# A change to a kernel

A Trainium2 kernel in Tile. Each change is traced through the code before it is run; then its result is given, and at the end why.

## The inputs

From the reference program:

~~~python
D_MODEL = 1024
BATCH = 1
SEQ = 1024
DEPTH = 2
NORM_EPS = 1e-5
N_EVEN = (DEPTH + 1) // 2
N_ODD = DEPTH // 2
POOL_WINDOWS = (2, 4, 8, 16)
N_POOL_GROUPS = len(POOL_WINDOWS)
POOL_WIDTH = D_MODEL
POOL_GC = POOL_WIDTH // N_POOL_GROUPS
CONV_WIDTH = D_MODEL
CONV_K = 3
EVEN_WIDTH = POOL_WIDTH + CONV_WIDTH
EVEN_IN = POOL_WIDTH + 3 * CONV_WIDTH + EVEN_WIDTH
HEAD_DIM = 64
N_HEADS = D_MODEL // HEAD_DIM
N_KV_HEADS = 2
GROUP = N_HEADS // N_KV_HEADS
ATTN_WIDTH = N_HEADS * HEAD_DIM
KV_WIDTH = N_KV_HEADS * HEAD_DIM
ODD_IN = ATTN_WIDTH + 2 * KV_WIDTH + ATTN_WIDTH
WINDOW = 128
Q_BLOCK = 128
ROPE_THETA = 500000.0
ROT_DIMS = HEAD_DIM // 4
kernel_name = "hybrid_pool_shortconv_swa_sink_trunk"
_first_inputs = setup_inputs
~~~

The reference program's inputs, by name, type and shape:

~~~text
x: float32 [1, 1024, 1024]
positions: int32 [1, 1024]
norm_g: float32 [2, 1024]
w_in_even: float32 [1, 1024, 6144]
w_pool: float32 [1, 4, 256, 256]
pool_scale: float32 [1, 1024]
conv_w: float32 [1, 3, 1024]
w_out_even: float32 [1, 2048, 1024]
w_in_odd: float32 [1, 1024, 2304]
b_in_odd: float32 [1, 2304]
attn_sinks: float32 [1, 16]
w_out_odd: float32 [1, 1024, 1024]
b_out_odd: float32 [1, 1024]
final_norm_g: float32 [1024]
~~~

## The kernel

This version passes the check below. Parts that the changes do not touch are left out, as marked.

~~~python
import contextlib
from fractions import Fraction
import concourse.bass as bass
import concourse.tile as tile
from concourse import mybir
from concourse.masks import make_identity
from concourse._compat import with_exitstack
F32 = mybir.dt.float32
F32R = mybir.dt.float32r
BF16 = mybir.dt.bfloat16
I32 = mybir.dt.int32
AF = mybir.ActivationFunctionType
ALU = mybir.AluOpType
AX = mybir.AxisListType
PSUM = bass.MemoryType.PSUM
P = 128
D = 1024
S = 1024
KT = D // P
NB = S // P
HALF = 512
WINDOWS = (2, 4, 8, 16)
HD = 64
NH = 16
EPS = 1e-5
NEG = -3.0e38
INV_FREQ = (1.0, 0.1939227432012558, 0.03760603070259094, 0.007292664609849453,
            0.0014142135623842478, 0.00027424818836152554, 5.3182957344688475e-05,
            1.0313385246263351e-05)
WARM = 8
W_BUFS = 9
T3_BUFS = 14
LEAD = 3
AHEAD = 6
AHEAD1 = 9
WO_FIRST = [(0, 0), (1, 0), (0, 1), (1, 1)]
WO_PLAN = {(1, 0, 0): [(0, 2)], (1, 0, 2): [(1, 2)], (1, 0, 4): [(0, 3)], (1, 0, 6): [(1, 3)]}
STEPS = (1, 3, 4, 6)
PI_DIGITS = "3.14159265358979323846264338327950288419716939937510582097494459230781640628620899"
C_G1, C_G2, C_PS, C_W0, C_W1, C_W2, C_BZ, C_BO, C_BQ = (8 * i for i in range(9))
NCOL = 72
def _turn_pieces(n, bits):
    rest = 1 / (2 * Fraction(PI_DIGITS))
    step = Fraction(1, 2) ** (bits + 2)
    out = []
    for _ in range(n):
        q = round(rest / step)
        out.append(float(q * step))
        rest -= q * step
        step /= 2 ** bits
    return out
def _sin_cos_coeffs():
    pi = Fraction(PI_DIGITS)
    s, c, fact = [], [], Fraction(1)
    for n in range(0, 16):
        if n:
            fact *= n
        t = pi ** n / fact * (-1) ** (n // 2)
        (s if n % 2 else c).append(float(t))
    return s[:7], c[:8]
@with_exitstack
def trunk(ctx, tc, x, xT, g1, pos, cols, w_in, w_pool, w_out, w_l1, b_kv, sinks, w_o, g_fin, out):
    nc = tc.nc
    mm, tr = nc.tensor.matmul, nc.tensor.transpose
    act = nc.scalar.activation
    tt, stt, ts = nc.vector.tensor_tensor, nc.vector.scalar_tensor_tensor, nc.vector.tensor_scalar
    ptt = nc.gpsimd.tensor_tensor
    const = ctx.enter_context(tc.tile_pool(name="const", bufs=1))
    h1_dram = tc.dram_tile([2, D // 32, HALF, 32], F32, name="h1_dram")
    c_dram = tc.dram_tile([AHEAD, 2, P, HALF], F32, name="c_dram")
    o_dram = tc.dram_tile([16, 2, P, HALF], F32, name="o_dram")
    c1_dram = tc.dram_tile([AHEAD1, 2, P, HALF], F32, name="c1_dram")
    q_dram = tc.dram_tile([2, HD, NH, S], F32, name="q_dram")
    z_dram = tc.dram_tile([KT, P, S], F32, name="z_dram")
    pools = {}
    turn = [0]
    def psA(name=None):
        if "l1" in pools:
            return psB()
        turn[0] += 1
        return pools["ps"].tile([P, HALF], F32, name=name or ("psA", "psD")[turn[0] % 2], bufs=2)
    def psB(dtype=F32):
        return pools["ps"].tile([P, HALF], dtype, name="psB", bufs=4)
    colt = const.tile([P, NCOL], F32, name="colt")
    ident = const.tile([P, P], F32, name="ident")
    make_identity(nc, ident)
    identr = const.tile([P, P], F32R, name="identr")
    nc.vector.tensor_copy(out=identr, in_=ident)
    ones = const.tile([P, P], F32, name="ones")
    nc.gpsimd.memset(ones, 1.0)
    onesr = const.tile([P, P], F32R, name="onesr")
    nc.vector.tensor_copy(out=onesr, in_=ones)
    warm = const.tile([P, 1], F32, name="warm")
    act(out=warm, in_=ones[:, 0:1], func=AF.Silu)
    umask = const.tile([P, 1, P], I32, name="umask")
    nc.gpsimd.memset(umask, 1)
    nc.gpsimd.affine_select(out=umask[:, 0, :], in_=umask[:, 0, :], pattern=[[1, P]],
                            compare_op=ALU.is_gt, fill=0.0, base=0, channel_multiplier=-1)
    cinv = const.tile([P, 16], F32, name="cinv")
    for i in range(16):
        nc.gpsimd.memset(cinv[:, i:i + 1], 1.0 / (i + 1))
    rcol0 = const.tile([P, NB], F32, name="rcol0")
    rcol1 = const.tile([P, NB], F32, name="rcol1")
    def col(base, i):
        return colt[:, base + i:base + i + 1]
    def rsqrt_mean(pool, out_ap, sums, n, part=None):
        v = pool.tile([P, 8], F32, name="rs_v", bufs=2)[:, :n]
        y = pool.tile([P, 8], F32, name="rs_y", bufs=2)[:, :n]
        a = pool.tile([P, 8], F32, name="rs_a", bufs=2)[:, :n]
        if n == 1:
            h = pool.tile([P, 1], F32, name="rs_h", bufs=2)
            for dst, c in ((v, 1.0), (h, -0.5)):
                ts(out=dst, in0=sums, scalar1=part, scalar2=c / D, op0=ALU.add, op1=ALU.mult)
        else:
            ts(out=v, in0=sums, scalar1=1.0 / D, scalar2=EPS, op0=ALU.mult, op1=ALU.add)
        ts(out=y.bitcast(I32), in0=v.bitcast(I32), scalar1=-0.5, scalar2=float(0x5F3759DF),
           op0=ALU.mult, op1=ALU.add)
        for it in range(3):
            if n == 1:
                stt(out=a, in0=y, scalar=h, in1=y, op0=ALU.mult, op1=ALU.mult)
            else:
                tt(out=a, in0=y, in1=y, op=ALU.mult)
                stt(out=a, in0=a, scalar=-0.5, in1=v, op0=ALU.mult, op1=ALU.mult)
            stt(out=out_ap if it == 2 else y, in0=a, scalar=1.5, in1=y, op0=ALU.add, op1=ALU.mult)
    def diag_r(rcol, s):
        r = rcol[:, 4 * s:4 * s + 4]
        rh = const.tile([P, 4], F32R, name="rh", bufs=2)
        rl = const.tile([P, 4], F32, name="rl", bufs=2)
        nc.vector.tensor_copy(out=rh, in_=r)
        tt(out=rl, in0=r, in1=rh.bitcast(F32), op=ALU.subtract)
        dg = wp.tile([P, 2, 4, P], F32R, name="W")
        for i, v in enumerate((rh.bitcast(F32), rl)):
            tt(out=dg[:, i], in0=ident.unsqueeze(1).to_broadcast([P, 4, P]),
               in1=v.unsqueeze(2).to_broadcast([P, 4, P]), op=ALU.mult)
        return dg
    def spread_r(dg, bank):
        for i in range(2):
            mm(bank, lhsT=onesr, rhs=dg[:, i], start=(i == 0), stop=(i == 1))
        return bank
    def col_sums(acc):
        bank = psB()
        for b in range(4):
            mm(bank[:, 2 * b:2 * b + 2], lhsT=acc[:, b * P:(b + 1) * P], rhs=ones[:, 0:2],
               start=True, stop=True)
        return bank[:, 0:8].rearrange("p (b x) -> p b x", x=2)[:, :, 0]
    def split(dst_h, dst_l, src, sub=tt):
        nc.scalar.copy(out=dst_h, in_=src)
        sub(out=dst_l, in0=src, in1=dst_h.bitcast(F32), op=ALU.subtract)
    def mm3(dst, parts):
        n = len(parts)
        for i, (ah, al, bh, bl) in enumerate(parts):
            mm(dst, lhsT=ah, rhs=bh, start=(i == 0), stop=False)
            mm(dst, lhsT=ah, rhs=bl, start=False, stop=False)
            mm(dst, lhsT=al, rhs=bh, start=False, stop=(i == n - 1))
    def hs(s):
        return slice(s * HALF, (s + 1) * HALF)
    cos = const.tile([P, NB, 1, 8], F32, name="cos")
    sin = const.tile([P, NB, 1, 8], F32, name="sin")
    def rope_tables(pr):
        def rt(name, dtype=F32):
            return pr.tile([P, NB, 8], dtype, name=name)
        posi = pr.tile([P, NB], I32, name="posi")
        nc.sync.dma_start(out=posi, in_=pos)
        posf = pr.tile([P, NB, 1], F32, name="posf")
        nc.vector.tensor_copy(out=posf[:, :, 0], in_=posi)
        ang = rt("ang")
        for i, f in enumerate(INV_FREQ):
            ts(out=ang[:, :, i], in0=posf[:, :, 0], scalar1=f, scalar2=None, op0=ALU.mult)
        ah, al = rt("ah", F32R), rt("al")
        nc.vector.tensor_copy(out=ah, in_=ang)
        tt(out=al, in0=ang, in1=ah.bitcast(F32), op=ALU.subtract)
        MAGIC = 1.5 * 2.0 ** 23
        tq, tr_, tf = rt("tq"), rt("tr_"), rt("tf")
        def frac(dst, src):
            ts(out=tr_, in0=src, scalar1=MAGIC, scalar2=None, op0=ALU.add)
            ts(out=tr_, in0=tr_, scalar1=-MAGIC, scalar2=None, op0=ALU.add)
            tt(out=dst, in0=src, in1=tr_, op=ALU.subtract)
        first = True
        pieces = _turn_pieces(5, 12)
        for i, c in enumerate(pieces):
            for a in ((ah.bitcast(F32), al) if i < 4 else (ah.bitcast(F32),)):
                ts(out=tq, in0=a, scalar1=c, scalar2=None, op0=ALU.mult)
                for _ in range(2 if i < 2 else 1):
                    frac(tq, tq)
                if first:
                    nc.vector.tensor_copy(out=tf, in_=tq)
                    first = False
                else:
                    tt(out=tf, in0=tf, in1=tq, op=ALU.add)
        frac(tf, tf)
# ... lines 191 to 202 left out
    sink = const.tile([P, NH], F32, name="sink")
    nsink = const.tile([P, NH], F32, name="nsink")
    bkv = const.tile([P, 256], F32, name="bkv")
    def small_loads():
        nc.sync.dma_start(out=bkv, in_=b_kv.to_broadcast([P, 256]))
        nc.sync.dma_start(out=sink, in_=sinks.to_broadcast([P, NH]))
        ts(out=nsink, in0=sink, scalar1=-1.0, scalar2=None, op0=ALU.mult)
    wp = ctx.enter_context(tc.tile_pool(name="wp", bufs=W_BUFS, side="right"))
    p0 = tc.alloc_tile_pool(name="l0", bufs=4, side="right")
    def W(shape, dtype=F32):
        return wp.tile(shape, dtype, name="W")
    def T():
        return p0.tile([P, 16 + S], F32, name="T", bufs=4)
    def t3(dtype=F32):
        return pools["t3"].tile([P, HALF], dtype, name="t3", bufs=pools.get("t3n", T3_BUFS))
    KP = [P, KT, P]
    units = [w_out[m, kh] for s in range(2) for m in range(8) for kh in range(2)]
    raws, done = [], []
    def load_to(n):
        while len(raws) < min(n, len(units)):
            raws.append(W(KP))
            nc.sync.dma_start(out=raws[-1], in_=units[len(raws) - 1])
    def split_to(n):
        load_to(n)
        while len(done) < min(n, len(units)):
            h, lo = W(KP, F32R), W(KP, F32R)
            split(h, lo, raws[len(done)])
            done.append([(h[:, k, :], lo[:, k, :]) for k in range(KT)])
    taken = [0]
    def take(ahead=1):
        i = taken[0]
        taken[0] += 1
        split_to(i + 1 + ahead)
        load_to(i + 3 + ahead)
        return done[i]
    ordered = contextlib.ExitStack()
    def order():
        ordered.enter_context(tc.manual_schedule(
            engines={mybir.EngineType.Activation, mybir.EngineType.DVE, mybir.EngineType.SP}))
    order_ = ("A11", "S2", "S1", "S3", "A12", "A22", "S4")
    class Strassen:
        def __init__(self, src, pairs, first, c_dram, bank, s1, u2, keep0):
            self.src, self.pairs, self.first, self.c_dram = src, pairs, first, c_dram
            self.bank, self.s1, self.u2, self.keep0 = bank, s1, u2, keep0
            pr = [(i, n) for j in range(0, first, 2) for n in ("A11", "A12")
                  for i in range(j, min(j + 2, first))]
            pr += [(i, n) for i in range(first) for n in order_ if n not in ("A11", "A12")]
            pr += [(i, n) for i in range(first, len(pairs)) for n in order_]
            if keep0 is False:
                for i in range(first - 1):
                    pr.remove((i, "S4"))
                    pr.insert(pr.index((i + 1, "S2")) + 1, (i, "S4"))
            self.prods, self.at = pr, {p: i for i, p in enumerate(pr)}
            self.wraw, self.wsum, self.whl, self.ops = {}, {}, {}, {}
            self.prepared, self.lead, self.made = 0, 0, {}
            self.kept, self.c_bank, self.ahead = {}, {}, {}
            self.store, self.rest, self.defer = nc.sync.dma_start, None, False
        def load_w(self, i, j):
            self.wraw[i, j] = W(KP)
            nc.sync.dma_start(out=self.wraw[i, j], in_=self.src[self.pairs[i][j]])
        def load_for(self, n):
            if n < len(self.prods):
                i, what = self.prods[n]
                if what == "A11":
                    self.load_w(i, 0)
                if i < self.first and what == "S2":
                    self.load_w(i, 0)
                    self.load_w(i, 1)
        def prepare_to(self, n):
            while self.prepared < min(n, len(self.prods)):
# ... lines 273 to 277 left out
                a11, a12 = wraw[i, 0][:, 0:4], wraw[i, 0][:, 4:8]
                if not ahead:
                    if (i, 1) not in wraw:
                        self.load_w(i, 1)
                    a21, a22 = wraw[i, 1][:, 0:4], wraw[i, 1][:, 4:8]
# ... lines 283 to 287 left out
                if what == "S4":
                    tt(out=a12, in0=a12, in1=a11, op=ALU.subtract)
                src = a11 if what in ("A11", "S2") else a12 if what in ("A12", "S4") else \
                    a21 if what == "S3" else a22 if what == "A22" else self.wsum[i]
                hl = W([P, 2, 4, P], F32R)
                split(hl[:, 0], hl[:, 1], src)
# ... lines 294 to 299 left out
                elif i + 1 < len(self.pairs):
                    if what == "A12" or i < self.first and what == "S3":
                        self.load_w(i + 1, 0)
                    if what == "A22":
                        self.load_w(i + 1, 1)
        def product(self, dst, i, what, b, start=True):
            self.prepare_to(self.at[i, what] + 1 + self.lead)
            w, x = self.whl[i, what], self.ops[b]
            for k in range(4):
                for n, (hw, hx) in enumerate(((0, 0), (0, 1), (1, 0))):
                    mm(dst, lhsT=w[:, hw, k], rhs=x[hx][:, k], start=start and k + n == 0,
                       stop=k == 3 and n == 2, skip_group_check=not start)
        def go_ahead(self, *steps):
            for st in steps:
                i, what = self.prods[len(self.ahead)]
                j = int(what == "A12")
# ... lines 316 to 318 left out
                t = self.kept[i][:, j]
                nc.scalar.copy(out=t, in_=self.c_bank[i])
                if i or not self.keep0:
                    self.store(out=self.c_dram[i, j], in_=t)
                    t = self.c_dram[i, j]
                self.ahead[i, j] = t
                self.prepare_to(min(len(self.ahead) + LEAD, 2 * self.first + 3))
                for f in st:
                    f()
        def pair(self, i, outs, c11, steps=((),) * 5, after=lambda: None):
            bank, product = self.bank, self.product
            def run(n):
                for f in steps[n]:
                    f()
            if i < self.first:
                p1, c = self.ahead[i, 0], self.ahead[i, 1]
                if i or not self.keep0:
                    p1, c = t3(), t3()
                    for j, t in enumerate((p1, c)):
                        nc.sync.dma_start(out=t, in_=self.ahead[i, j])
                c11(c)
            else:
                p1 = t3()
                b1 = bank()
                product(b1, i, "A11", "B11")
                nc.scalar.copy(out=p1, in_=b1)
            o12, o21, o22 = outs
            u2_ = self.u2(i)
            b2 = bank()
            product(b2, i, "S2", "T2")
            tt(out=u2_, in0=b2, in1=p1, op=ALU.add)
            self.finish_pair()
            run(0)
            b3 = bank()
# ... lines 353 to 366 left out
            def rest():
                product(b3, i, "S4", "B22", False)
                tt(out=o12, in0=b3, in1=u2_, op=ALU.add)
                run(4)
                after()
            if self.defer:
                self.rest = rest
            else:
                rest()
        def finish_pair(self):
            if self.rest:
                self.rest, f = None, self.rest
                f()
    def cast(o, src, ks):
        return [lambda k=k: nc.scalar.copy(out=o[0][:, k], in_=src[:, k]) for k in ks]
    def low(o, src, ks):
        return [lambda k=k: tt(out=o[1][:, k], in0=src[:, k], in1=o[0][:, k].bitcast(F32),
                               op=ALU.subtract) for k in ks]
    def combine(out, a, b, op, ks):
        return [lambda k=k: tt(out=out[:, k], in0=a[:, k], in1=b[:, k], op=op) for k in ks]
    HK = (slice(0, 2), slice(2, 4))
    def run(steps):
        for f in steps:
            f()
    ps0 = tc.alloc_tile_pool(name="ps0", bufs=8, space=PSUM)
    bp = tc.alloc_tile_pool(name="bp", bufs=1)
    def bank():
        return ps0.tile([P, HALF], F32, name="b")
    U, Z, CH, BZ = ({} for _ in range(4))
    pairs = []
    def add(d, i, m0, m1):
        d[i] = len(pairs)
        pairs.append((m0, m1))
# ... lines 400 to 408 left out
    st0 = Strassen(w_in, pairs, AHEAD, c_dram, bank,
                   lambda i: pools["t3"].tile([P, 4, P], F32, name="S1", bufs=2) if i else
# ... lines 411 to 413 left out
    for n in ("T1", "B22", "B21", "T3", "T2", "B11"):
        ops[n] = tuple([bp.tile([P, 4, HALF], F32R, name=f"{n}{'hl'[i]}") for i in range(2)])
    yp = tc.alloc_tile_pool(name="yp", bufs=1)
    xp = tc.alloc_tile_pool(name="xp", bufs=1, side="right")
    Y = {n: yp.tile([P, 4, HALF], F32, name=f"y{n}") for n in ("11", "21", "12", "22")}
    wu = const.tile([P, 128], F32, name="wu")
    nc.vector.memset(wu, 0.0)
    wu = wu.bitcast(BF16)
    def warm_up(n):
        wb = bank()
        for _ in range(n):
            mm(wb[:, 0:256], lhsT=wu[:, 0:P], rhs=wu, start=True, stop=True)
    order()
    ss = const.tile([P, NB], F32, name="ss0")
    xb = {}
    gB = W([P, D])
    def load_x(b):
        xb[b] = T()[:, 0:D] if b < 4 else xp.tile([P, D], F32, name=f"x{b}")
        nc.sync.dma_start(out=xb[b], in_=x[b * P:(b + 1) * P, :])
    def square(b):
        act(out=W([P, D], BF16), in_=xb[b], func=AF.Square, accum_out=ss[:, b:b + 1])
    def normed(b):
        stt(out=xb[b], in0=xb[b], scalar=rcol0[:, b:b + 1], in1=gB, op0=ALU.mult, op1=ALU.mult)
    def turned(b):
        s, bb = divmod(b, 4)
        for kh in range(2):
            bk = bank()
            for i in range(4):
                k = 4 * kh + i
                tr(bk[:, i * P:(i + 1) * P], xb[b][:, k * P:(k + 1) * P], ident)
            (nc.vector.tensor_copy if kh and b < 4 else nc.scalar.copy)(
                out=Y[f"{kh + 1}{s + 1}"][:, :, bb * P:(bb + 1) * P],
                in_=bk.rearrange("p (k c) -> p k c", c=P))
# ... lines 447 to 480 left out
    tp = tc.alloc_tile_pool(name="tp", bufs=1, side="right", reuse_waits="tile")
    ops["T4"] = tuple([tp.tile([P, 4, HALF], F32R, name=f"T4{'hl'[i]}") for i in range(2)])
# ... lines 483 to 493 left out
    pools["t3"] = tc.alloc_tile_pool(name="bt", bufs=1, reuse_waits="tile")
    st0.lead = LEAD
    spilled, last = [], []
    def spill(f, s, t):
        spilled.append(nc.sync.dma_start(out=o_dram[f, s], in_=t))
# ... lines 499 to 517 left out
    def parts(src):
        res = []
        for s in range(2):
            h, lo = t3(F32R), t3(F32R)
            split(h, lo, half(src, s))
            res.append((h, lo))
        return res
    def half(t, s):
        return t[:, 16 + s * HALF:16 + (s + 1) * HALF]
    def silu_(dst, src):
        act(out=dst, in_=src, func=AF.Silu)
    def z_pair(i):
        o = [[t3(), t3()], [t3(), t3()]]
        pair(i, (o[0][1], o[1][0], o[1][1]), lambda b1: silu_(o[0][0], b1))
        for d in range(2):
            for s in range(2):
                if d or s:
                    silu_(o[d][s], o[d][s])
        return o
    def load_mix(g):
        raw = W([P, 2, 256])
        nc.sync.dma_start(out=raw, in_=w_pool[g])
        hl = W([P, 2, 2, 256], F32R)
        split(hl[:, 0], hl[:, 1], raw)
        return hl
    def mix(g, o, pl):
        w = load_mix(g)
        for s in range(2):
            for d in range(2):
                f = 2 * g + d
                dst = bank()
                mm3(dst, [(w[:, 0, c, d * P:(d + 1) * P], w[:, 1, c, d * P:(d + 1) * P],
                           pl[c][s][0], pl[c][s][1]) for c in range(2)])
                stt(out=o[d][s], in0=dst, scalar=col(C_PS, f), in1=o[d][s],
                    op0=ALU.mult, op1=ALU.mult)
                spill(f, s, o[d][s])
    def u_pair(g):
        ua = [T(), T()]
        for t in ua:
            nc.gpsimd.memset(t[:, 0:16], 0.0)
        pair(U[g], (half(ua[0], 1), half(ua[1], 0), half(ua[1], 1)),
             lambda c: nc.scalar.copy(out=half(ua[0], 0), in_=c))
        return [windows(t, WINDOWS[g]) for t in ua]
    def ch_pair(j):
        c0, c1, h0, h1_ = (t3() for _ in range(4))
        pair(CH[j], (c1, h0, h1_), lambda c: nc.scalar.copy(out=c0, in_=c))
        cu = T()
        nc.gpsimd.memset(cu[:, 0:16], 0.0)
        tt(out=half(cu, 0), in0=c0, in1=h0, op=ALU.mult)
        tt(out=half(cu, 1), in0=c1, in1=h1_, op=ALU.mult)
# ... lines 568 to 574 left out
    def bz_pair(j, v):
# ... lines 576 to 579 left out
        tt(out=b1_, in0=b1_, in1=v[:, hs(1)], op=ALU.mult)
        for s, (b, z) in enumerate(((b0, z0), (b1_, z1))):
            silu_(z, z)
            if f == 15:
                last.append(T()[:, 0:HALF])
                tt(out=last[s], in0=z, in1=b, op=ALU.mult)
                continue
            tt(out=z, in0=z, in1=b, op=ALU.mult)
            spill(f, s, z)
    def gated(g, src):
        pl = [parts(t) for t in src]
        mix(g, z_pair(Z[g]), pl)
    for g in range(4):
        src = u_pair(g)
        for j in (2 * g, 2 * g + 1):
            if j % 2 and g:
                gated(g, src)
            v = ch_pair(j)
            bz_pair(j, v)
        if g == 0:
            gated(g, src)
            with tc.tile_pool(name="rope", bufs=1) as pr, tc.issue_after(spilled[-1].ins):
# ... lines 602 to 608 left out
    big = ctx.enter_context(tc.tile_pool(name="big", bufs=16, reuse_waits="tile"))
    ps = tc.alloc_tile_pool(name="ps", bufs=4, space=PSUM, reuse_waits="tile")
    pools["ps"] = ps
    def U2(dtype=F32R):
        return big.tile([P, 2, HALF], dtype, name="U")
    late = []
    r0 = tc.alloc_tile_pool(name="r0", bufs=16, reuse_waits="tile")
    def operands(s, raw):
        res = []
        for f in range(0, 16, 2):
            h, lo = U2(), U2()
            for i in range(2):
                t = raw(f + i)
                split(h[:, i, :], lo[:, i, :], t)
                res.append((h[:, i, :], lo[:, i, :]))
            if s == 0 and f == 4:
                split_to(2)
        return res
    sp_order = contextlib.ExitStack()
    sp_order.enter_context(tc.manual_schedule(engines={mybir.EngineType.SP}))
    raw0 = {15: last[0]}
    for f in range(15):
        raw0[f] = r0.tile([P, HALF], F32, name="r")
        nc.sync.dma_start(out=raw0[f], in_=o_dram[f, 0])
        if f == 7:
            load_to(2)
# ... lines 635 to 638 left out
    yp = tc.alloc_tile_pool(name="y1", bufs=1, reuse_waits="tile")
    Y = {n: yp.tile([P, 4, HALF], F32, name=f"y{n}") for n in ("11", "21", "12", "22")}
    misc = tc.alloc_tile_pool(name="misc", bufs=1, side="right", reuse_waits="tile")
    bq_ = tc.alloc_tile_pool(name="b1", bufs=1, reuse_waits="tile")
    ops1 = {n: tuple([bq_.tile([P, 4, HALF], F32R, name=f"{n}{'hl'[i]}") for i in range(2)])
            for n in ("B11", "B21")}
    def t2():
        return misc.tile([P, HALF], F32, name="t2", bufs=4)
    def T2():
        return misc.tile([P, HALF], F32, name="T", bufs=4)
    def raw1(f):
        t = misc.tile([P, HALF], F32, name="raw", bufs=6)
        nc.sync.dma_start(out=t, in_=o_dram[f, 1])
        return t
    def put_aside(s, m, h1):
        hT = T2()
        nc.vector.transpose(out=hT, in_=h1.rearrange("p (r j) -> p j r", j=16))
        nc.sync.dma_start(
            out=h1_dram[s, 4 * m:4 * m + 4].rearrange("i (r j) c -> (i r) (j c)", j=16), in_=hT)
    rrow = [None, None]
    def stats1(s, acc):
        rsqrt_mean(const, rcol1[:, 4 * s:4 * s + 4], col_sums(acc), 4)
        rrow[s] = diag_r(rcol1, s)
    def spread1(s):
        dg, rrow[s] = rrow[s], misc.tile([P, HALF], F32, name="rrow", bufs=1)
        nc.scalar.copy(out=rrow[s], in_=spread_r(dg, psB()))
    def normed1(s, y):
        rb = rrow[s].unsqueeze(1).to_broadcast([P, 2, HALF])
        return [lambda k=k: tt(out=y[:, k], in0=y[:, k], in1=rb, op=ALU.mult) for k in HK]
    acc = None
    for s in range(2):
        for m in range(8):
            xin = T2()
            nc.sync.dma_start(out=xin, in_=xT[m * P:(m + 1) * P, hs(s)])
            if s == m == 0:
                sp_order.close()
# ... lines 675 to 682 left out
            if s == 1:
                y, o = (Y["11"], ops1["B11"]) if m < 4 else (Y["21"], ops1["B21"])
                if m == 0:
                    stats1(0, acc)
# ... lines 687 to 690 left out
                elif m in (3, 6):
                    run(cast(o, y, HK) + low(o, y, HK))
            if s == 0 and m == 7:
                oHL = operands(1, raw1)
            h1 = t2()
# ... lines 696 to 699 left out
            if m == 0:
                acc = misc.tile([P, HALF], F32, name="acc", bufs=2)
                act(out=acc, in_=h1, func=AF.Square)
            else:
                act(out=xin, in_=h1, func=AF.Square)
                tt(out=acc, in0=acc, in1=xin, op=ALU.add)
            put_aside(s, m, hb)
    st1 = Strassen(w_l1, [(8, 9)] + [(2 * i, 2 * i + 1) for i in (0, 1, 2, 3, 5, 6, 7, 8)],
                   AHEAD1, c1_dram, lambda: pools["ps"].tile([P, HALF], F32, name="b"),
                   lambda i: keep.tile([P, 4, P], F32, name="S1", bufs=1), lambda i: t3(), False)
    st1.ops.update(ops1)
    st1.load_for(0)
    st1.load_for(1)
    st1.prepare_to(2)
    ps.release()
    pools["ps"] = ps = tc.alloc_tile_pool(name="ps1", bufs=4, space=PSUM, reuse_waits="tile")
    pools["l1"] = True
    y11, y12, y21, y22 = Y["11"], Y["12"], Y["21"], Y["22"]
    class Tiles:
        def __init__(self):
            self.t = [U2(), U2()]
        def __getitem__(self, ix):
            k = ix[1]
            return self.t[k.start // 2] if isinstance(k, slice) else self.t[k // 2][:, k % 2]
    o1 = st1.ops
    st1.store = nc.scalar.dma_start
    st1.go_ahead([], [lambda: stats1(1, acc)], [lambda: spread1(1)],
                 [lambda: run(normed1(1, y22) + normed1(1, y12))])
    misc.release()
    keep = ctx.enter_context(tc.tile_pool(name="keep", bufs=1, side="right", reuse_waits="tile"))
    kT = keep.tile([P, 4, S], F32R, name="kT")
    vtok = keep.tile([P, NB, P], F32, name="vtok")
    neg = keep.tile([P, 1], F32, name="neg")
    nc.gpsimd.memset(neg, NEG)
    tp = tc.alloc_tile_pool(name="tp1", bufs=1, side="right", reuse_waits="tile")
    for n in ("T2", "T1", "T3", "T4"):
        o1[n] = (Tiles(), Tiles())
    o1["B22"] = tuple([tp.tile([P, 4, HALF], F32R, name=f"B22{'hl'[i]}") for i in range(2)])
    st1.go_ahead(combine(y12, y22, y12, ALU.subtract, HK),
                 cast(o1["T3"], y12, HK) + combine(y11, y12, y11, ALU.add, HK),
                 cast(o1["T2"], y11, HK) + low(o1["T3"], y12, HK),
# ... lines 741 to 747 left out
    pools["t3"] = ctx.enter_context(tc.tile_pool(name="t3b", bufs=1, reuse_waits="tile"))
    pools["t3n"] = 14
    st1.lead = LEAD
    p1_ = tc.alloc_tile_pool(name="l1", bufs=2, reuse_waits="tile")
    kvt = {}
    st1.defer = True
    st1.pair(0, [kvt.setdefault(n, t3()) for n in ((0, 1), (1, 0), (1, 1))],
             lambda c: kvt.setdefault((0, 0), c))
    def rotary(x, n, b):
        x1, x2 = x[:, :, 0:8], x[:, :, 8:16]
        c = cos[:, b, :, :].to_broadcast([P, n, 8])
        s_ = sin[:, b, :, :].to_broadcast([P, n, 8])
        t = [p1_.tile([P, n, 8], F32, name=f"rot{i}", bufs=2) for i in range(4)]
        ptt(out=t[0], in0=x1, in1=c, op=ALU.mult)
        ptt(out=t[1], in0=x2, in1=s_, op=ALU.mult)
        ptt(out=t[2], in0=x2, in1=c, op=ALU.mult)
        ptt(out=t[3], in0=x1, in1=s_, op=ALU.mult)
        ptt(out=x1, in0=t[0], in1=t[1], op=ALU.subtract)
        ptt(out=x2, in0=t[2], in1=t[3], op=ALU.add)
    khl = {}
    def kv(b):
# ... lines 769 to 772 left out
        kk = p1_.tile([P, 2, 1, HD], F32, name="kk")
# ... lines 774 to 776 left out
        kh = p1_.tile([P, 2, 2, HD], F32R, name="kh", bufs=3)
        kl = p1_.tile([P, 2, 2, HD], F32R, name="kl", bufs=3)
        kd = kk.to_broadcast([P, 2, 2, HD])
        nc.scalar.copy(out=kh, in_=kd)
        tt(out=kl, in0=kd, in1=kh.bitcast(F32), op=ALU.subtract)
        khl[b] = (kh, kl)
    def transpose_k(b):
        kh, kl = khl.pop(b)
        bank = psB(F32R)
        for g in range(2):
            tr(bank[:, 2 * g * P:(2 * g + 1) * P], kh[:, g], identr)
            tr(bank[:, (2 * g + 1) * P:(2 * g + 2) * P], kl[:, g], identr)
        nc.scalar.copy(out=kT[:, :, b * P:(b + 1) * P],
                       in_=bank.rearrange("p (a c) -> p a c", c=P).bitcast(F32))
    tabs = []
    for i, src in enumerate((cos, sin)):
        ex = p1_.tile([P, NB, 8, NH], F32, name="ex")
        nc.gpsimd.tensor_copy(out=ex, in_=src.rearrange("p b o i -> p (b o) i").unsqueeze(3)
                              .to_broadcast([P, NB, 8, NH]))
        tab = p1_.tile([P, S], F32, name=f"tab{i}", bufs=1)
        for s in range(2):
            bk = psB()
            for bb in range(4):
                tr(bk[:, bb * P:(bb + 1) * P], ex[:, 4 * s + bb].rearrange("p i h -> p (i h)"),
                   ident)
            nc.scalar.copy(out=tab[:, hs(s)], in_=bk)
        tabs.append(tab)
    kv_steps = [lambda: kv(0), lambda: kv(1)]
    for b in range(NB):
        if b + 2 < NB:
            kv_steps.append(lambda b=b: kv(b + 2))
        kv_steps.append(lambda b=b: transpose_k(b))
    def between(n=5):
        return [[kv_steps.pop(0)] if kv_steps else [] for _ in range(n)]
    def q_store(t, s, x, biased):
        hi, lo = t3(F32R), t3()
        if biased:
            nc.scalar.copy(out=hi, in_=x)
            tt(out=lo, in0=x, in1=hi.bitcast(F32), op=ALU.subtract)
        else:
            act(out=hi, in_=x, func=AF.Identity, bias=col(C_BQ, t))
            stt(out=lo, in0=x, scalar=col(C_BQ, t), in1=hi.bitcast(F32), op0=ALU.add,
                op1=ALU.subtract)
        for j, o in enumerate((hi.bitcast(F32), lo)):
            (nc.sync if j else nc.scalar).dma_start(out=q_dram[j, 8 * t:8 * t + 8, :, hs(s)].rearrange(
                "i h c -> (i h) c"), in_=o)
    def turn_pair(s, x1, x2):
        c, sn = tabs[0][:, hs(s)], tabs[1][:, hs(s)]
        a, b, d = t3(), t3(), t3()
        stt(out=a, in0=x1, scalar=col(C_BQ, 0), in1=c, op0=ALU.add, op1=ALU.mult)
        stt(out=b, in0=x2, scalar=col(C_BQ, 1), in1=sn, op0=ALU.add, op1=ALU.mult)
        stt(out=d, in0=x2, scalar=col(C_BQ, 1), in1=c, op0=ALU.add, op1=ALU.mult)
        stt(out=x1, in0=x1, scalar=col(C_BQ, 0), in1=sn, op0=ALU.add, op1=ALU.mult)
        tt(out=a, in0=a, in1=b, op=ALU.subtract)
        tt(out=d, in0=d, in1=x1, op=ALU.add)
        q_store(0, s, a, True)
        q_store(1, s, d, True)
    def q_pair(i):
        o = {n: t3() for n in ((0, 1), (1, 0), (1, 1))}
        def done(s):
            if i:
                for j in range(2):
                    q_store(2 * i + j, s, o[j, s], False)
            else:
                kv_steps.insert(2 + 4 * s, lambda: turn_pair(s, o[0, s], o[1, s]))
        steps = between()
        steps[3].append(lambda: done(0))
        st1.pair(1 + i, [o[0, 1], o[1, 0], o[1, 1]], lambda c: o.setdefault((0, 0), c), steps,
                 lambda: done(1))
    for i in range(4):
        q_pair(i)
    for f in kv_steps:
        f()
    p1_.release()
    pe = ctx.enter_context(tc.tile_pool(name="pe", bufs=2, reuse_waits="tile"))
    woH, woL = [None] * 16, [None] * 16
    wo_raw = {}
    def fetch_wo(n, k2):
        wo_raw[n, k2] = W([P, 2, HALF])
        nc.sync.dma_start(out=wo_raw[n, k2], in_=w_o[n, k2])
    def load_wo(n, k2):
        if (n, k2) not in wo_raw:
            fetch_wo(n, k2)
        raw = wo_raw[n, k2]
        h, lo = U2(), U2()
        split(h, lo, raw)
        for i in range(2):
            woH[8 * n + 2 * k2 + i], woL[8 * n + 2 * k2 + i] = h[:, i], lo[:, i]
    def t4(dtype=F32):
        return t3(dtype).rearrange("p (h c) -> p h c", c=P)
    qraw = {}
    def load_q(b, js):
        if (b, js) not in qraw and b < NB:
            qraw[b, js] = [t4(), t4()]
            for g, raw in enumerate(qraw[b, js]):
                h = 8 * g + 4 * js
                nc.sync.dma_start(out=raw, in_=q_dram[:, :, h:h + 4, b * P:(b + 1) * P].rearrange(
                    "a d h c -> (a d) h c"))
    def queries(b, js):
        load_q(b, js)
        load_q(*((b, 1) if js == 0 else (b + 1, 0)))
        res = []
        for raw in qraw.pop((b, js)):
            t = pe.tile([P, HALF], F32R, name="qT", bufs=4)
            nc.scalar.copy(out=t, in_=raw.rearrange("p h c -> p (h c)"))
            res.append(t)
        return res
    pts = {}
    def scores(b, js, qT):
        cols_ = slice(8 * js, 8 * js + 8)
        smax = pe.tile([P, 8], F32, name="smax")
        den = pe.tile([P, 8], F32, name="den")
        res = [pe.tile([P, 4, P], F32, name=f"pt{js}", bufs=2) for _ in range(2)]
        um = umask.to_broadcast([P, 2, P])
        def pair(g, i2):
            bank = psB()
            bv = bank.rearrange("p (h c) -> p h c", c=256)
            at = 4 * g + 2 * i2
            for i in range(2):
                lq = qT[g][:, (2 * i2 + i) * P:(2 * i2 + i + 1) * P]
                lo, dst = (0, bv[:, i, P:256]) if b == 0 else ((b - 1) * P, bv[:, i, :])
                mm(dst, lhsT=lq, rhs=kT[:, 2 * g, lo:(b + 1) * P], start=True, stop=False)
                mm(dst, lhsT=lq, rhs=kT[:, 2 * g + 1, lo:(b + 1) * P], start=False, stop=True)
            if b == 0:
                nc.vector.copy_predicated(out=bv[:, :, P:256], mask=um,
                                          data=neg.unsqueeze(1).to_broadcast([P, 2, P]))
            else:
                nc.vector.copy_predicated(out=bv[:, :, P:256], mask=um, data=bv[:, :, 0:P])
            m = smax[:, at:at + 2]
            nc.vector.tensor_reduce(out=m, in_=bv[:, :, P:256], axis=AX.X, op=ALU.max)
            stt(out=m, in0=m, scalar=-0.125, in1=nsink[:, 8 * js + at:8 * js + at + 2],
                op0=ALU.mult, op1=ALU.min)
            for i in range(2):
                act(
                    out=res[g][:, 2 * i2 + i, :], in_=bv[:, i, P:256], func=AF.Exp, scale=0.125,
                    bias=smax[:, at + i:at + i + 1], accum_out=den[:, at + i:at + i + 1])
        def norm():
            es = pe.tile([P, 8], F32, name="es")
            tt(out=es, in0=sink[:, cols_], in1=smax, op=ALU.add)
            act(out=es, in_=es, func=AF.Exp)
            tt(out=es, in0=den, in1=es, op=ALU.add)
            nc.vector.reciprocal(out=es, in_=es)
            for g in range(2):
                ptt(out=res[g], in0=res[g],
                    in1=es[:, 4 * g:4 * g + 4].unsqueeze(2).to_broadcast([P, 4, P]), op=ALU.mult)
        def last():
            pair(1, 1)
            norm()
        return res, [lambda: pair(0, 0), lambda: pair(0, 1), lambda: pair(1, 0), last]
    z_out = []
    def gates():
        for at_, s_, c in z_out:
            act(out=c, in_=c, func=AF.Silu, bias=col(C_BZ, at_))
        for at_, s_, c in z_out:
            nc.scalar.dma_start(out=z_dram[at_, :, hs(s_)], in_=c)
        z_out.clear()
    def z_pair(i, steps):
        o = {n: t3() for n in ((0, 1), (1, 0), (1, 1))}
        def most():
            z_out.extend((2 * i + j, s_, o[j, s_]) for j, s_ in ((0, 0), (1, 1), (1, 0)))
            gates()
        steps[3].append(most)
        st1.pair(5 + i, [o[0, 1], o[1, 0], o[1, 1]], lambda c: o.setdefault((0, 0), c), steps,
                 lambda: z_out.append((2 * i, 1, o[0, 1])))
    vp = {}
    def values(b):
        t = pe.tile([P, 4, HD], F32R, name="vp", bufs=3)
        v = vtok[:, b, :].rearrange("p (g d) -> p g d", d=HD)
        split(t[:, 0::3, :], t[:, 1:3, :], v)
        vp[b] = t
    def probs(b, js):
        terms = []
        for g in range(2):
            bank = psB()
            for i in range(4):
                tr(bank[:, i * P:(i + 1) * P], pts[b, js][g][:, i, :], ident)
            curH, curL = t4(F32R), t4(F32R)
            split(curH, curL, bank.rearrange("p (h c) -> p h c", c=P))
            if b:
                prvH, prvL = t4(F32R), t4(F32R)
                for a, t in ((prvH, curH), (prvL, curL)):
                    nc.gpsimd.affine_select(out=a, in_=t.bitcast(F32), pattern=[[0, 4], [-1, P]],
                                            compare_op=ALU.is_gt, fill=0.0, base=0,
                                            channel_multiplier=1)
                    nc.gpsimd.affine_select(out=t, in_=t.bitcast(F32), pattern=[[0, 4], [1, P]],
                                            compare_op=ALU.is_ge, fill=0.0, base=0,
                                            channel_multiplier=-1)
                terms.append((vp[b - 1], g, prvH, prvL))
            terms.append((vp[b], g, curH, curL))
        return terms
    def attend(b, js, terms):
        dst = []
        for g in range(2):
            bank = psA("psA")
            ops = [(v[:, 2 * g:2 * g + 2, :].rearrange("p a d -> p (a d)"), p)
                   for v, gg, h, lo in terms if gg == g for p in (h, lo)]
            for i, (v, p) in enumerate(ops):
                mm(bank, lhsT=v, rhs=p, start=(i == 0), stop=(i == len(ops) - 1))
            dst.append(bank.rearrange("p (j c) -> p j c", c=P))
        low, at, zt = t4(), t4(), t4()
        nc.sync.dma_start(out=zt, in_=z_dram[4 * js:4 * js + 4, :, b * P:(b + 1) * P].rearrange(
            "m p c -> p m c"))
        for g in range(2):
            own, other = slice(g * HD, (g + 1) * HD), slice((1 - g) * HD, (2 - g) * HD)
            nc.scalar.copy(out=low[own], in_=dst[g][other])
            tt(out=at[own], in0=dst[g][own], in1=low[own], op=ALU.add)
        tt(out=at, in0=at, in1=zt, op=ALU.mult)
        aH = pe.tile([P, 4, P], F32R, name="aH", bufs=3)
        aL = pe.tile([P, 4, P], F32R, name="aL", bufs=3)
        split(aH, aL, at)
        return aH, aL
    def weights_at(*at):
        for n, k2 in WO_PLAN.get(at, ()):
            load_wo(n, k2)
    def project(b, js, a, dst, parts, between, summed):
        for i in range(len(parts) * 4):
            n, c = parts[i // 4]
            kk = i % 4
            k = 4 * js + kk
            if i in STEPS and between:
                between.pop(0)()
            weights_at(b, js, i)
            o = dst[i // 4]
            mm(o, lhsT=a[0][:, kk, :], rhs=woH[8 * n + k][:, c], start=(k == 0), stop=False)
            mm(o, lhsT=a[0][:, kk, :], rhs=woL[8 * n + k][:, c], start=False, stop=False)
            mm(o, lhsT=a[1][:, kk, :], rhs=woH[8 * n + k][:, c], start=False, stop=(k == KT - 1))
            if js and kk == 3:
                summed(i // 4, slice(n * HALF + c.start, n * HALF + c.stop))
    def finish(b, h2, ss):
        r = pe.tile([P, 1], F32, name="rfin")
        if b == NB - 1:
            rsqrt_mean(const, r, ss[:, 2:3], 1, ss[:, 0:1])
            ts(out=h2[:, hs(1)], in0=h2[:, hs(1)], scalar1=r, scalar2=None, op0=ALU.mult)
            act(out=h2[:, hs(0)], in_=h2[:, hs(0)], func=AF.Copy, scale=r)
            for n in (1, 0):
                nc.sync.dma_start(out=out[b * P:(b + 1) * P, hs(n)], in_=h2[:, hs(n)])
            return
        rsqrt_mean(const, r, ss[:, 1:2], 1, ss[:, 0:1])
        act(out=h2, in_=h2, func=AF.Copy, scale=r)
        nc.scalar.dma_start(out=out[b * P:(b + 1) * P, :], in_=h2)
    halves = [(0, slice(0, HALF)), (1, slice(0, HALF))]
    thirds = [(0, slice(0, HALF)), (1, slice(0, 256)), (1, slice(256, HALF))]
    prev, terms = [], {}
    for js in range(2):
        pts[0, js], steps = scores(0, js, queries(0, js))
        z_pair(js, [[]] + [[f] for f in steps])
    values(0)
    for js in range(2):
        qT = queries(1, js)
        terms = probs(0, js)
        pts[1, js], steps = scores(1, js, qT)
        steps = [[]] + [[f] for f in steps]
        if js:
            for i, a_ in enumerate(WO_FIRST):
                steps[min(2 + i // 2, 4)].append(lambda a_=a_: fetch_wo(*a_))
        z_pair(2 + js, steps)
        if js:
            st1.finish_pair()
            gates()
        prev.append(attend(0, js, terms))
    tp.release()
    ps.release()
    pools["ps"] = ctx.enter_context(tc.tile_pool(name="ps2", bufs=4, space=PSUM,
                                                 reuse_waits="tile"))
    del pools["l1"]
    end = ctx.enter_context(tc.tile_pool(name="end", bufs=1, side="right", reuse_waits="tile"))
    gfin = end.tile([P, D], F32, name="gfin")
    nc.sync.dma_start(out=gfin, in_=g_fin.to_broadcast([P, D]))
    for n, k2 in WO_FIRST:
        load_wo(n, k2)
    for b in range(1, NB + 1):
        last = b == NB
        if not last:
            values(b)
        a, dst = [], []
        def summed(i, c):
            junk = dst[i]
            tt(out=h2[:, c], in0=dst[i], in1=h2[:, c], op=ALU.add)
            act(out=junk, in_=h2[:, c], func=AF.Square, accum_out=ss[:, i:i + 1])
            if i == 0:
                ts(out=ss[:, 0:1], in0=ss[:, 0:1], scalar1=D * EPS, scalar2=None, op0=ALU.add)
            ptt(out=h2[:, c], in0=h2[:, c], in1=gfin[:, c], op=ALU.mult)
            if last and i == 1:
                tt(out=ss[:, 0:1], in0=ss[:, 0:1], in1=ss[:, 1:2], op=ALU.add)
        for js in range(2):
            steps = []
            if js == 0:
                h2 = W([P, D])
                sb, bb = divmod(b - 1, 4)
                nc.sync.dma_start(
                    out=h2.rearrange("p (f c) -> p f c", c=32),
                    in_=h1_dram[sb, :, bb * P:(bb + 1) * P, :].rearrange("f p c -> p f c"))
                ss = pe.tile([P, 3], F32, name="ss")
            if b + 1 < NB:
                qT = queries(b + 1, js)
            if not last:
                terms = probs(b, js)
            if b + 1 < NB:
                pts[b + 1, js], steps = scores(b + 1, js, qT)
            if js == 0:
                dst = [psA("psD") for _ in range(2)]
                if last:
                    dst = [dst[0], dst[1][:, 0:256], psB()[:, 0:256]]
            project(b, js, prev[js], dst, thirds if last else halves, steps, summed)
            for f in steps:
                f()
            if not last:
                a.append(attend(b, js, terms))
        finish(b - 1, h2, ss)
        prev = a
def tile_trunk(tc, *args):
    with tc.manual_schedule(engines={mybir.EngineType.PE}):
        trunk(tc, *args)
def kernel(**inputs):
# ... lines 1091 to 1095 left out
    def stationary(w):
        k, n = w.shape
        return f(w.reshape(k // P, P, n // P, P).transpose(2, 1, 0, 3))
    def cols(v):
        return v.reshape(-1, P).T
# ... lines 1101 to 1104 left out
    arrays = {
        "x": f(a["x"][0]),
        "xT": f(a["x"][0].T),
        "g1": f(a["norm_g"][0][None]),
        "pos": f(a["positions"].reshape(NB, P).T),
        "cols": f(np.concatenate(
            [cols(a["norm_g"][0]), cols(a["norm_g"][1]), cols(a["pool_scale"][0])]
# ... lines 1112 to 1125 left out
    args = [nc.dram_tensor(k, v.shape, mybir.dt.from_np(v.dtype), kind="ExternalInput").ap()
            for k, v in arrays.items()]
    o = nc.dram_tensor("out", (S, D), F32, kind="ExternalOutput").ap()
# ... lines 1129 to 1133 left out
~~~

## The check

Each version is built for the chip and then run in the instruction-level simulator with its race detector on. The run must end, and the outputs must be finite and agree with the reference within bounds. A version can fail by a data race, a semaphore race, a deadlock, NaN or inf, wrong values, a read of memory that it has not written, or a refusal by the build. The simulator fills memory that was never written with NaN and refuses most reads of bytes that still belong to an earlier tile. Tile gives a tile its slot at its first write; tiles of one tag take their slots in the order in which the code first writes them, while other ready work may be reordered; a deadlock over slots is found when the kernel is built. The race detector takes semaphore waits and drains, with what follows from them, as order. Queue order serves between TensorE's matmuls and transposes, except in the row-tile case below; on another engine it does not order a compute instruction's write after an earlier compute instruction's read, whatever the distance. It also counts as data races, when nothing orders them, two engines on one PSUM bank and 32-partition quadrant, reads included; two matmuls from different row tiles of one tiling mode into one bank and quadrant; and two Pool instructions in which different Q7 cores both read or both write the same 16 partitions, the cores being counted from each operand's start partition. A wait on an engine's compute instruction covers its earlier compute instructions. Most reads of SBUF or PSUM bytes last written under another tensor's name are refused, padding included.

## Change 1, to the kernel above

~~~diff
--- before.py
+++ after.py
@@ -1017,23 +1017,26 @@
     halves = [(0, slice(0, HALF)), (1, slice(0, HALF))]
     thirds = [(0, slice(0, HALF)), (1, slice(0, 256)), (1, slice(256, HALF))]
     prev, terms = [], {}
+    z_pair(0, [[] for _ in range(5)])
+    steps = [[]]
     for js in range(2):
-        pts[0, js], steps = scores(0, js, queries(0, js))
-        z_pair(js, [[]] + [[f] for f in steps])
+        pts[0, js], fs = scores(0, js, queries(0, js))
+        steps += [[f] for f in fs]
     values(0)
+    z_pair(1, [steps[0], steps[1] + steps[5], steps[2] + steps[6], steps[3] + steps[7],
+               steps[4] + steps[8]])
     for js in range(2):
         qT = queries(1, js)
-        terms = probs(0, js)
-        pts[1, js], steps = scores(1, js, qT)
-        steps = [[]] + [[f] for f in steps]
+        terms = {}
+        pts[1, js], fs = scores(1, js, qT)
+        steps = [[lambda: terms.setdefault(0, probs(0, js))]] + [[f] for f in fs]
+        steps[3].append(lambda: prev.append(attend(0, js, terms[0])))
         if js:
             for i, a_ in enumerate(WO_FIRST):
                 steps[min(2 + i // 2, 4)].append(lambda a_=a_: fetch_wo(*a_))
         z_pair(2 + js, steps)
-        if js:
-            st1.finish_pair()
-            gates()
-        prev.append(attend(0, js, terms))
+    st1.finish_pair()
+    gates()
     tp.release()
     ps.release()
     pools["ps"] = ctx.enter_context(tc.tile_pool(name="ps2", bufs=4, space=PSUM,
~~~

### Trace

1. The hunk, line by line.
   - `z_pair(0, [[] for _ in range(5)])` now comes first, with empty step lists. It touches tags `t3` and `b`, and `z_dram` planes 0 and 1.
   - `scores(0, 0)` and `scores(0, 1)` are both made before pair 6. Their eight closures go into a nine-entry list (`qT`, `smax`, `den`, `pt0`, `pt1`, `psB`).
   - `values(0)` now precedes `z_pair(1, ...)`, which gets five merged lists.
   - In the second loop `probs(0, js)` becomes a closure in `steps[0]`, and `attend(0, js, terms[0])` a closure in `steps[3]` (`t3`, `psB`, `z_dram`, `aH`, `aL`).
   - `st1.finish_pair(); gates()` stand after the loop.

2. List shapes. `steps = [[]]` plus four plus four gives indices 0 to 8. The merged call uses 0, 1+5, 2+6, 3+7 and 4+8, so five lists with no index out of range. `z_pair` then appends `most` to the fourth list. The shape is sound.

3. When does each list run? `pair` calls `run(0)` after `finish_pair()`. `run(4)` sits in `rest`, which `st1.defer = True` postpones to the next pair's `finish_pair`. The calls for 1 to 3 are in the left-out lines 353 to 366. The printed `rest` holds only `run(4)`, so list 3 belongs to the non-deferred part, and within any list the closures run in list order through `for f in steps[n]: f()`.

4. Does `probs(0, 0)` see finished probabilities? Merged list 4 holds both `last` closures. They run at `finish_pair` inside `z_pair(2)`, ahead of `run(0)`, which calls `probs(0, 0)`. Both `norm()` calls are therefore recorded before any transpose of `pts[0, js]`. For `z_pair(3)`, `probs(0, 1)` comes later still. This ordering is what the delay to `steps[0]` secures.

5. Do the closures bind the wrong `js` or `terms`? Lists 0 and 3 run inside `z_pair(2 + js, steps)`, before the loop variable moves on and before `terms = {}` is rebound. `terms[0]` is set by list 0 before list 3 reads it. `prev` receives js 0, then js 1. The binding is right.

6. `pe` slots. `qT` has `bufs=4`: `queries(0, 0)` and `queries(0, 1)` fill all four, and the next two are first written after the recorded score matmuls of merged lists 1 to 3, with list 4 still pending at that point. `queries(1, 0)` writes its first `qT` before `z_pair(2)` is called, so it needs a slot that has become free, such as that of `queries(0, 0)`'s g=0 tile. Its last users are the g=0 closures in lists 1 and 2, already issued, so that slot frees. The second can take the slot of the g=0 tile of js 1, whose last reader is in list 2 too. The last reader of a g=1 tile is `pair(1, 1)` of list 4, issued in `z_pair(2)`'s `finish_pair`. The copy is on ScalarE, which is not in the PE manual order; would ScalarE block if a copy had to wait for such a slot? The `order()` context may have been closed in left-out lines. The scheduler may put other ready ScalarE work ahead, and `pair(1, 1)` of js 0 does not read the new `qT`. The earlier code had the same shape: js 1's g=1 closure was pending while `queries(1, 0)` wrote, though there the slots recycled were those of js 0, already finished. The printed lines do not establish a cycle.

7. `smax`, `den` and `es` have two slots and the merged pair of scores uses two. `pt0` and `pt1` have two slots each: `scores(1, 0)` first writes `pt0` in list 1 of `z_pair(2)`, after `probs(0, 0)` in list 0. These fit.

8. `t3` slots, 14. At list 3 of `z_pair(2)` the printed holders are `c`, `u2_`, `o21`, `o22`, the previous pair's `o[0, 1]` awaiting `gates`, four `curH`/`curL` tiles, and two `qraw[1, 1]` tiles: 11. `attend` adds `zt`, `low` and `at`: 14. It fits exactly if `p1` is dead by then, which lines 353 to 366 would show and which cannot be confirmed here.

9. Who writes what `attend` reads from `z_dram`? The read is `z_dram[4 * js:4 * js + 4, :, b * P:(b + 1) * P]`, columns 0 to 127 for b=0, thus half s=0. The writer is `gates()`, through `most`, which adds `(2 * i + j, s_, o[j, s_])` for (0,0), (1,1), (1,0).
   - js=0 reads planes 0 to 3. Planes 0 and 1 at s=0 are stored by `most` of `z_pair(0)`, planes 2 and 3 by `most` of `z_pair(1)`. `attend(0, 0)` runs in `z_pair(2)`, so all are written.
   - js=1 reads planes 4 to 7. Planes 4 and 5 at s=0 are stored by `most` of `z_pair(2)`. Planes 6 and 7 at s=0 are stored by `most` of `z_pair(3)`, the very call in which `attend(0, 1)` runs.

10. Which comes first in that call? The caller does `steps[3].append(lambda: prev.append(attend(...)))`, then appends the two `fetch_wo` closures, and only then enters `z_pair`, whose `steps[3].append(most)` puts `most` last. List 3 is thus: score closure, `attend(0, 1)`, two fetches, `most`. The load of `zt` is issued before the stores of planes 6 and 7 are traced. Tile derives dependencies from the traced order, so it sees a read followed by a write and holds the stores behind the load. It cannot turn the pair around.

11. Could those bytes have been written otherwise? The only printed store into `z_dram` is in `gates()`. `z_out` at `most` of `z_pair(2)` holds planes 4 and 5 and the late `(2, 1)` entry. The entry added by `finish_pair` in `z_pair(3)` is `(4, 1)`, not yet stored and in the other half. So `z_dram[6:8, :, 0:128]` has no writer at that read. The old code called `attend(0, 1, terms)` after `z_pair(3)` had run `most`, `st1.finish_pair()` and `gates()`.

12. Consequence: `zt[:, 2:4]` takes never-written DRAM, filled with NaN by the simulator. `tt(out=at, in0=at, in1=zt, op=ALU.mult)` would carry it into `aH`/`aL` and rows 0 to 127 of the output. The remaining moves are benign: `finish_pair` after the loop issues the final `rest` and list 4 before `ps.release()`, and `values(0)` reads only `vtok`, from the earlier `kv(0)`.

13. Weighing. The read of unwritten `z_dram` planes 6 and 7 is certain on every schedule. Slot trouble in steps 6 and 8 is only possible. The forecast is a failure at the `zt` load of `attend(0, 1)`: a read of memory never written, with NaN as its visible form if the simulator reports it by value.

Verdict before the run: it reads memory that it has not written, or goes out of bounds (chance of passing: 3 in 100).

### Result

The version produced NaN or inf.

~~~text
NonfiniteError: z_dram_67 has 32768 nan elements, 50%
~~~

## Trying a fix

Steps 9 to 11 found this. The load of `zt` in `attend(0, 1)` takes planes 4 to 7, or 4·128·128 = 65536 elements; unwritten planes 6 and 7 supply 32768, the message's 50%. The message prints `z_dram_67` for `z_dram`.

~~~diff
--- before.py
+++ after.py
@@ -1031,5 +1031,5 @@
         pts[1, js], fs = scores(1, js, qT)
         steps = [[lambda: terms.setdefault(0, probs(0, js))]] + [[f] for f in fs]
-        steps[3].append(lambda: prev.append(attend(0, js, terms[0])))
+        steps[3 + js].append(lambda: prev.append(attend(0, js, terms[0])))
         if js:
             for i, a_ in enumerate(WO_FIRST):
~~~

For js 1, `attend` moves to list 4, which `rest` runs in the closing `finish_pair()`, after `most` has traced the stores of planes 6 and 7. There `js` and `terms` still hold the second round's values. The four `curH`/`curL` tiles live longer, but about ten `t3` tiles are live at that point against 14. The two `psB` banks follow the last score closure. A later race that the NaN hid is the main remaining risk. Chance of passing: 86 in 100.

The patched version passed the check.

The run confirms that the moved line clears the NaN with no other fault; the patched version was not run on a chip. The patch cures the fault: the `zt` load for js=1 is now traced after its writers. It gives up running that `attend` amid the pair's products, since list 4 follows the last of them; js=0 keeps list 3. The run does not test the forecast's count of about ten `t3` tiles.

## Why change 1 failed

The deciding rule is that Tile derives order from the traced sequence: it holds a store behind an earlier-traced load of the same bytes, and never supplies a load with a store traced later. Before the change, `attend` stood after `z_pair`, and for js=1 also after `finish_pair` and `gates`. By the code, a chip would be harmed too: the attention output would be multiplied with stale DRAM contents in place of gates (not run).

The trace in hindsight. The forecast before the run was right. Steps 10 and 11 decided it, and both hold. Steps 3, 6 and 8 leaned on left-out lines: the place where list 3 runs, the context that `order()` opens, and whether `p1` is dead when 14 `t3` tiles are counted. `values(0)` reading bytes from `kv(0)` rests on left-out lines as well. The failing version was built and reached a read, so the slot cycles doubted in steps 6 and 8 did not stop the build. The patched version passes with the `qT` and `t3` buffer counts unchanged and with `attend(0, 0)` still in list 3.

To carry over. When a call moves into a step list that another function later appends to, write out the final list and check that every tile or DRAM plane that the kernel fills and the moved call reads has its write traced earlier, at the last trip as well as the first.
